# A change to a kernel

A Trainium2 kernel in Tile. Each change is traced through the code before it is run; then its result is given, and at the end why.

## The inputs

From the reference program:

~~~python
D_MODEL = 1024
BATCH = 1
SEQ = 1024
DEPTH = 2
GRID_W = 64
CTX_LEN = 256
D_MIX = D_MODEL
N_GROUPS = 4
GROUP_W = D_MIX // N_GROUPS
NA_HEADS = 4
NA_HEAD_DIM = GROUP_W // NA_HEADS
NA_WIN_R_MAX = 8
NA_WIN_C = 16
POOL_WINDOWS = (2, 4, 8, 16)
POOL_CH = GROUP_W // len(POOL_WINDOWS)
FNO_GROUPS = 4
FNO_CH = GROUP_W // FNO_GROUPS
MLA_HEADS = 4
MLA_NOPE = 64
MLA_ROPE = 32
MLA_V = GROUP_W // MLA_HEADS
MLA_Q_RANK = 256
MLA_KV_RANK = 128
ROPE_BASE = 10000.0
Q_BLOCK = 128
PROJ_SIZES = (GROUP_W, GROUP_W, GROUP_W, GROUP_W, GROUP_W, MLA_Q_RANK, MLA_KV_RANK, MLA_ROPE)
D_IN = 5 * GROUP_W + MLA_Q_RANK + MLA_KV_RANK + MLA_ROPE
N_EXPERTS = 16
EC_CAPACITY_FACTOR = 2
D_EXPERT = 1024
EPS = 1e-6
kernel_name = 'hybrid_diffusion_parallel_head_groups'
~~~

The reference program's inputs, by name, type and shape:

~~~text
x: float32 [1, 1024, 1024]
c: float32 [1, 1024]
ctx: float32 [1, 256, 1024]
c_ctx: float32 [1024]
ada_w: float32 [2, 1024, 6144]
ada_b: float32 [2, 6144]
norm1_g: float32 [2, 1024]
norm2_g: float32 [2, 1024]
w_in: float32 [2, 1024, 1696]
na_bias: float32 [2, 4, 15, 31]
pool_w: float32 [2, 4, 64, 64]
pool_scale: float32 [2, 256]
fno_w: float32 [2, 256, 256]
mla_q_norm: float32 [2, 256]
mla_w_uq: float32 [2, 256, 384]
mla_kv_norm: float32 [2, 128]
mla_w_uk: float32 [2, 128, 256]
mla_w_uv: float32 [2, 128, 256]
grp_norm: float32 [2, 4, 256]
w_out: float32 [2, 1024, 1024]
router_w: float32 [2, 1024, 16]
exp_w_gate: float32 [2, 16, 1024, 1024]
exp_w_up: float32 [2, 16, 1024, 1024]
exp_w_down: float32 [2, 16, 1024, 1024]
final_norm: float32 [1024]
~~~

## The kernel

This version passes the check below. Parts that the changes do not touch are left out, as marked.

~~~python
import itertools
import numpy as np
import concourse.bass as bass
import concourse.tile as tile
from concourse import mybir
from concourse.masks import make_identity
F32 = mybir.dt.float32
F32R = mybir.dt.float32r
I32 = mybir.dt.int32
U32 = mybir.dt.uint32
AF = mybir.ActivationFunctionType
ALU = mybir.AluOpType
AX = mybir.AxisListType
L = 1024
LC = 256
D = 1024
DEPTH = 2
NT = 8
NTC = 2
KT = 8
H = 4
NE = 16
CAP = 128
CAPC = 32
EPS = 1e-6
WIN_C = 16
NEG = -1e30
NWP = 6
NM = 4
# ... lines 30 to 35 stand in the diff
SMALL = ((16, 28), (64, 6), (256, 8), (512, 7))
MLA_SCALE = 96 ** -0.5
C_QA, C_KA, C_VA, C_PL, C_FL, C_QC = 0, 256, 512, 768, 1024, 1280
V_N1, V_N2, V_QN, V_KN, V_GN = 0, 8, 16, 18, 19
V_ROWS = 27
def f32(ap):
    return ap.bitcast(F32)
class Kernel:
    def __init__(self, nc, tc, a, dbg=None):
        self.nc, self.tc, self.a, self.dbg = nc, tc, a, dbg or {}
    def wpage(self, shape, dt=F32, name="wp"):
        return self.sb.tile(shape, dt, name=name, tag="wp", bufs=NWP)
    def half(self, shape, dt=F32, name="hp"):
        return self.sb.tile(shape, dt, name=name, tag="hp", bufs=NHP)
    def small(self, shape, dt=F32, name="sm"):
        n = int(np.prod(shape[1:]))
        size, bufs = next((z, b) for z, b in SMALL if n <= z)
        return self.sb.tile(shape, dt, name=name, tag=f"s{size}", bufs=bufs)
    def b1(self, shape, name="b1"):
        return self.ps.tile(shape, F32, name=name, tag="b1", bufs=8 - NM)
    def m1(self, shape, name="m1"):
        return self.ps.tile(shape, F32, name=name, tag="m1", bufs=NM)
    def split(self, hi, lo, src, scale=None, lo_on=None):
        if scale is None:
            self.nc.scalar.activation(hi, src, AF.Copy)
            (lo_on or self.nc.vector).tensor_tensor(lo, src, f32(hi), ALU.subtract)
        else:
            self.nc.scalar.activation(hi, src, AF.Copy, scale=scale)
            self.nc.vector.scalar_tensor_tensor(lo, src, scale, f32(hi), op0=ALU.mult, op1=ALU.subtract)
    def mm(self, out, l, r, start, stop):
        self.nc.tensor.matmul(out, l, r, start=start, stop=stop)
    def mm3(self, out, lh, ll, rh, rl, start, stop):
        self.mm(out, lh, rh, start, False)
        self.mm(out, lh, rl, False, False)
        self.mm(out, ll, rh, False, stop)
# ... lines 71 to 82 stand in the diff
        nc.vector.tensor_scalar(t, t, -0.5, 1.5, op0=ALU.mult, op1=ALU.add)
        nc.vector.tensor_tensor(out, r, t, ALU.mult)
    def sumsq(self, out, src, width):
        scr = self.scr
        self.nc.scalar.activation(scr[:, :width], src, AF.Square, accum_out=out)
    def brow(self, out, row, width):
        self.nc.sync.dma_start(out, bass.AP(tensor=row.tensor, offset=row.offset, ap=[[0, 128], [1, width]]))
    def setup(self):
        nc, a, cs = self.nc, self.a, self.cst
        self.scr = cs.tile([128, 1024], mybir.dt.bfloat16, name="scr")
        self.mhalf = cs.tile([128, 16], F32, name="mhalf")
        nc.gpsimd.memset(self.mhalf, -0.5)
        self.ident = cs.tile([128, 128], F32, name="ident")
        make_identity(nc, self.ident)
        self.ident2 = cs.tile([128, 64], F32, name="ident2")
        nc.vector.tensor_tensor(self.ident2, self.ident[:, :64], self.ident[:, 64:], ALU.add)
        rows = self.half([128, 128], name="vrows")
        nc.scalar.dma_start(rows, a["vrows"])
        p = self.b1([128, 128])
        self.tr(p, rows)
        self.vec = cs.tile([128, 128], F32, name="vec")
        nc.vector.tensor_copy(self.vec, p)
        self.cc = cs.tile([128, KT, 32], F32, name="cc")
        nc.vector.memset(self.cc, 0.0)
        o = DEPTH * V_ROWS
        for r in range(2):
# ... lines 109 to 116 left out
    def ada(self, i, r, ahead=0):
        nc, a = self.nc, self.a
        p, w = None, {}
        for s in range(KT + ahead):
            if s < KT:
                w[s] = [self.half([128, 1024], name="ada_w") for _ in range(2)]
# ... lines 123 to 138 left out
        nc.vector.tensor_tensor(m, p, b, ALU.add)
# ... lines 140 to 145 left out
    def mod_feature(self, i, m):
# ... lines 147 to 154 left out
        for c in range(2):
            nc.vector.tensor_scalar(f[:, c, 1], f[:, c, 1], 1.0, None, op0=ALU.add)
            nc.vector.tensor_tensor(f[:, c, 1], f[:, c, 1], g, ALU.mult)
# ... lines 158 to 160 left out
    def load_x(self, t):
        x = self.half([128, 1024], name="x")
        self.nc.sync.dma_start(x, self.xin[t * 128:(t + 1) * 128, :])
        return x
    def take_x(self, t):
        if t in self.early:
            return self.early.pop(t)
        if t not in self.xs:
            return self.load_x(t)
        nc, x = self.nc, self.xs.pop(t)
        place, yh, yl = self.extra
        for n in range(2):
# ... lines 173 to 176 left out
            nc.vector.tensor_tensor(x[:, s], p, x[:, s], ALU.add)
        return x
    def normed(self, t0, n):
        xn = []
        ss = self.small([128, 4], name="ss1")
        for t in range(n):
            x = self.take_x(t0 + t)
            self.sumsq(ss[:, t:t + 1], x, 1024)
            xn.append(x)
        r = self.small([128, 4], name="rs1")
        self.rstd(r[:, :n], ss[:, :n], n, 1024)
        for t in range(n):
            self.nc.vector.tensor_scalar(xn[t], xn[t], r[:, t:t + 1], None, op0=ALU.mult)
# ... lines 190 to 195 left out
    def norm1_start(self):
        xn = self.normed(0, 4)
        o = [self.half([128, 2, 512], name="xnT") for _ in range(4)]
        for k in range(KT):
# ... lines 200 to 202 left out
            else:
                self.nc.scalar.activation(dst, p, AF.Copy)
        return o
    def norm1(self, i, side, start, then):
        nc = self.nc
        f = self.modf[i]
        self.hT = [[self.half([128, 1024], F32R, name=f"hT{k}") for k in range(KT)],
                   [self.wpage([128, 2, 1024], F32R, name=f"hTl{k}") for k in range(4)]]
        self.hTc = [self.wpage([128, 8, 256], F32R, name=f"hTc{j}") for j in range(2)]
        for t0, n in GROUPS[i]:
            c = int(t0 >= NT)
            if t0 == 0 and start:
                src = lambda k: start[k // 2][:, k % 2]
            else:
                src = lambda k, xn=self.normed(t0, n): self.normed_T(xn, k)
            for k in range(KT):
                p = src(k)
                y = self.small([128, 512], name="yn")[:, :n * 128]
                nc.scalar.activation(y, p, AF.Identity, bias=f[:, c, 0, k:k + 1], scale=f[:, c, 1, k:k + 1])
# ... lines 222 to 226 left out
            else:
                next(side, None)
# ... lines 229 to 234 left out
    def proj_latent(self, i):
# ... lines 236 to 247 left out
        def tile(t):
# ... lines 249 to 256 left out
            nc.scalar.activation(q[:, t % 2], p[:, :384], AF.Copy)
            nc.vector.tensor_copy(kr[:, t % 2], p[:, 384:])
        return [(load if t == 0 else None, lambda t=t: tile(t)) for t in range(NT + NTC)]
    def proj_va(self, i):
# ... lines 261 to 282 left out
        return [(load if t == 0 else None, lambda t=t: pair(t)) for t in range(0, NT + NTC, 2)]
    def proj_feat(self, i, c0, put, putc):
# ... lines 285 to 294 left out
        def compute(m):
            hi, lo = w[m]
            p = [self.m1([128, 512], name="pF") for _ in range(2)]
# ... lines 298 to 301 left out
            for n in range(2):
                put(m, n * 512, p[n])
            if putc is not None:
# ... lines 305 to 309 left out
    def put_q(self, tiles, alloc):
        def put(m, t0, p):
            for h in (2 * m, 2 * m + 1):
                r, o = (slice(0, 64), slice(64, 128))[::1 - 2 * (h % 2)]
                if t0 == 0:
                    tiles[h] = alloc(h)
                q = tiles[h][:, t0:t0 + p.shape[1]]
                self.nc.scalar.activation(q[r], p[r], AF.Copy, scale=0.125)
                self.nc.vector.scalar_tensor_tensor(q[o], p[r], 0.125, f32(q[r]), op0=ALU.mult, op1=ALU.subtract)
        return put
    def put_k(self, tiles, alloc):
        nc = self.nc
        def put(m, t0, p):
            for h in (2 * m, 2 * m + 1):
                r, o = (slice(0, 64), slice(64, 128))[::1 - 2 * (h % 2)]
                if t0 == 0:
                    tiles[h] = alloc(h)
                hi, lo = [x[:, t0:t0 + p.shape[1]] for x in tiles[h]]
                nc.scalar.activation(hi[r], p[r], AF.Copy)
                nc.vector.tensor_tensor(lo[r], p[r], f32(hi[r]), ALU.subtract)
                nc.scalar.activation(hi[o], p[r], AF.Copy)
                nc.vector.tensor_copy(lo[o], lo[r])
        return put
# ... lines 333 to 338 left out
    def pool_weights(self, i):
# ... lines 340 to 347 left out
        nc.gpsimd.tensor_tensor(w, w, sc.rearrange("p (m f) -> p m f", m=2), ALU.mult)
        return w
    def pool_mix(self, w, us, n, out):
# ... lines 351 to 354 left out
        T = lambda o, x, y: nc.vector.tensor_tensor(o, x, y, ALU.add)
        for m, u in enumerate(us):
# ... lines 357 to 367 left out
            for s, r in ((b1, slice(0, 64)), (b2, hi)):
                nc.vector.scalar_tensor_tensor(o[r], s[r, 8:8 + n], self.pw[r, m, 0:1], u[r, 8:8 + n], op0=ALU.mult,
                                               op1=ALU.subtract)
                for e, lo in ((0, 0), (8, n - 8)):
                    t = self.small([128, 8], name="pled")
                    nc.vector.tensor_tensor(t[r], s[r, 8 + lo:16 + lo], self.pedge[r, m, e:e + 8], ALU.mult)
# ... lines 374 to 382 left out
    def fno_weights(self, i):
# ... lines 384 to 389 left out
        for k in range(2):
# ... lines 391 to 393 left out
            nc.scalar.activation(raw[:, k], p, AF.Copy)
# ... lines 395 to 398 left out
    def fourier(self, i, fl, out):
# ... lines 400 to 402 left out
        for m in range(2):
            nc.vector.tensor_reduce(xa[:, m], fl[m].rearrange("p (t s) -> p s t", s=2), axis=AX.X, op=ALU.add)
# ... lines 405 to 416 left out
        nc.vector.tensor_scalar(nyq, pn, 1.0 / 256, None, op0=ALU.mult)
        U = []
        for s, op in ((0, ALU.add), (1, ALU.subtract)):
# ... lines 420 to 442 left out
        cT = [self.half([128, 1024], name="cT") for _ in range(2)]
        for n in range(2):
# ... lines 445 to 461 left out
            nc.scalar.activation(fs, F[1], AF.Copy)
            j = int(n == 0)
            top = 1024 - 256 * n - j
            for f in range(2):
                nc.vector.tensor_tensor(cT[f][:, cols], F[0][:, f], fs[:, f], ALU.subtract)
                nc.vector.tensor_tensor(cT[f][:, top:768 - 256 * n:-1], F[0][:, f, j:], fs[:, f, j:], ALU.add)
            yield
        for f in range(2):
            nc.vector.tensor_copy(cT[f][:, 512:513], nyq[:, f:f + 1])
        self.untranspose(cT, NT, out)
        yield
    def fourier_ctx(self, i, fl, out):
# ... lines 474 to 490 left out
        cT = self.small([128, 2, 256], name="cTc")
        for f in range(2):
# ... lines 493 to 498 left out
            nc.vector.tensor_copy(cT[:, f], p)
        self.untranspose([cT[:, 0], cT[:, 1]], NTC, out)
    def untranspose(self, cT, n, out):
        for t in range(n):
            p = self.b1([128, 256], name="unT")
            for f in range(2):
                self.tr(p[:, f * 128:(f + 1) * 128], cT[f][:, t * 128:(t + 1) * 128])
            out(t, p)
    def pt_split(self, *args):
        for _ in self.pt_steps(*args):
            pass
    def pt_steps(self, hi, lo, P, nchunk):
        for c0 in range(0, nchunk, 4):
            n = min(4, nchunk - c0)
            p = self.b1([128, 4, 128], name="pT")
            for c in range(n):
                self.tr(p[:, c], P[:, (c0 + c) * 128:(c0 + c + 1) * 128])
            self.split(hi[:, c0:c0 + n], lo[:, c0:c0 + n], p[:, :n])
            yield
# ... lines 518 to 523 left out
    def heads_T(self, o2):
        oT = self.small([128, 256], name="oT")
        self.nc.scalar.activation(oT, o2, AF.Copy)
        return oT
    def inv_sums(self, sums):
        rs = self.small([128, 2], name="rr")
        self.nc.vector.tensor_reduce(rs, sums, axis=AX.X, op=ALU.add)
        self.nc.vector.reciprocal(rs, rs)
        return rs
    def put_heads(self, oT, rs, out):
# ... lines 534 to 537 left out
        for q in range(2):
            nc.scalar.activation(out(q), p[:, q], AF.Copy, scale=rs[:, q:q + 1])
    def pipeline(self, units, side=iter(())):
        n = len(units)
        E = mybir.EngineType
        with self.tc.manual_schedule(engines={E.PE, E.DVE, E.Activation}):
            for s in range(-1, n + 5):
# ... lines 545 to 551 left out
                while todo:
                    todo = [g for g in todo if next(g, self) is not self]
                if s >= 3 and s % 2 and s - 3 < n:
                    units[s - 3].values(0)
                if s >= 4 and not s % 2 and s - 4 < n:
                    units[s - 4].values(1)
                if s >= 5 and s % 2 and s - 5 < n:
                    units[s - 5].finish()
                next(side, None)
            for _ in side:
                pass
    def ctx_units(self, q, k, v, scale, out):
        nc, K = self.nc, self
        class Unit:
            def __init__(u, h, j, first):
                u.h, u.j, u.first = h, j, first or u
            def scores(u):
                u.S = K.b1([128, 256], name="Sc")
                qs = slice(u.j * 128, (u.j + 1) * 128)
                ls, rs = q(u.h), k(u.h)
                for n, (l, r) in enumerate(zip(ls, rs)):
# ... lines 573 to 575 left out
                if scale != 1.0:
                    nc.vector.tensor_scalar(u.nm, u.nm, scale, None, op0=ALU.mult)
                yield
            def exps(u):
                if u.j == 0:
                    u.sums = K.small([128, 2, 1], name="smA")
                u.P = K.small([128, 256], name="Pc")
                nc.scalar.activation(u.P, u.S, AF.Exp, bias=u.nm, scale=scale, accum_out=u.first.sums[:, u.j])
                yield
            def turn(u):
# ... lines 586 to 589 left out
                yield from K.pt_steps(u.first.pch[:, :, qq], u.first.pcl[:, :, qq], u.P, 2)
            def values(u, part):
                if part == 0:
                    u.o2 = K.b1([128, 256], name="oA")
                    u.rs = K.inv_sums(u.sums)
                K.pv1(u.o2, v(u.h)[part], u.pch[:, part], u.pcl[:, part], part == 0, part == 1)
                if part:
                    u.oT = K.heads_T(u.o2)
            def finish(u):
                K.put_heads(u.oT, u.rs, lambda j: out(u.h, j))
# ... lines 600 to 605 left out
    def bias_tables(self, i, h):
# ... lines 607 to 610 left out
        src = bass.AP(tensor=pad.tensor, offset=pad.offset + (i * H + h) * 15 * 128, ap=[[1, 64], [128, 15], [1, 64]])
        nc.sync.dma_start(raw[0:64, 0:15], src)
        nc.sync.dma_start(raw[64:128, 1:16], src)
        for _ in range(4):
            yield
        tt = self.wpage([128, 23, 64], name="tt")
        m = self.cmask[:, None, :].to_broadcast([128, 14, 64])
        nc.gpsimd.tensor_tensor(tt[:, 0:14], raw[:, 1:15, ::-1], m, ALU.add)
# ... lines 619 to 623 left out
    def units_a(self, i, out):
        nc, k = self.nc, self
        class Unit:
# ... lines 627 to 636 left out
            def scores(u):
# ... lines 638 to 641 left out
                u.P = k.half([128, 6 * 128 + 256], name="PA")
# ... lines 643 to 645 left out
                def window(j, S, c):
                    nc.vector.tensor_tensor_reduce(out=u.P[:, c], in0=S, in1=bias[:, c], op0=ALU.add, op1=ALU.max,
                                                   scale=1.0, scalar=-3e38, accum_out=mx[:, j:j + 1])
# ... lines 649 to 661 left out
            def exps(u):
                if u.q == 0:
                    u.sums = k.small([128, 2, 2], name="smA")
                w, P, sm = u.w, u.P, u.first.sums[:, u.q]
                if u.inner:
                    nc.gpsimd.memset(P[:, w:w + 64], 0.0)
                nc.scalar.activation(P[:, u.n * 128:u.n * 128 + 256], u.S[1][:, 256:], AF.Exp, bias=u.nm,
                                     accum_out=sm[:, 1:2])
                yield
                nc.scalar.activation(P[:, :w], P[:, :w], AF.Exp, bias=u.nm, accum_out=sm[:, 0:1])
                yield
            def turn(u):
                if u.q == 0:
                    u.pth, u.ptl = k.wpage([128, 8, 256], F32R, name="pth"), k.wpage([128, 8, 256], F32R, name="ptl")
# ... lines 676 to 682 left out
                yield from k.pt_steps(pth[:, 6:8, qq], ptl[:, 6:8, qq], u.P[:, u.n * 128:], 2)
                yield from k.pt_steps(pth[:, c0:c0 + u.n, qq], ptl[:, c0:c0 + u.n, qq], u.P, u.n)
            def values(u, part):
                ch = [(c, k.vA[(u.c_lo + c) // 2][:, (u.c_lo + c) % 2, u.h]) for c in range(6 if u.inner else 4)]
                ch += [(6 + c, k.vA[4][:, c, u.h]) for c in range(2)]
                n = len(ch) // 2
                if part == 0:
                    u.o2 = k.b1([128, 256], name="oA")
                    u.rs = k.inv_sums(u.sums)
                for j in range(part * n, part * n + n):
                    c, v = ch[j]
                    k.pv1(u.o2, v, u.pth[:, c], u.ptl[:, c], j == 0, j == len(ch) - 1)
                if part:
                    u.oT = k.heads_T(u.o2)
            def finish(u):
                k.put_heads(u.oT, u.rs, lambda q: out(u.h, 2 * u.g + q))
# ... lines 699 to 705 left out
    def rope(self, x, heads, t0, n):
        nc = self.nc
        for half in range(2):
# ... lines 709 to 713 left out
            nc.vector.tensor_tensor(t[0], v1, c, ALU.mult)
            nc.vector.tensor_tensor(t[1], v2, s, ALU.mult)
            nc.vector.tensor_tensor(t[2], v1, s, ALU.mult)
            nc.vector.tensor_tensor(t[3], v2, c, ALU.mult)
            nc.vector.tensor_tensor(v1, t[0], t[1], ALU.subtract)
            nc.vector.tensor_tensor(v2, t[2], t[3], ALU.add)
    def mla_prep(self, i, ctx_q):
# ... lines 721 to 735 left out
        for t0 in range(0, NT + NTC, 2):
            c = t0 == NT
            do_q = ctx_q or not c
            src, kr = self.tokD[t0 // 2]
            src = [src[:, t] for t in range(2)]
            if not c:
                self.rope(kr.rearrange("p t (h d) -> p t h d", h=1), 1, t0, 2)
            rows = [self.half([128, 1024], name="qkvr") for _ in range(2)]
            ss = self.small([128, 2, 2], name="ssD")
            for t in range(2):
                if do_q:
                    self.sumsq(ss[:, 0, t:t + 1], src[t][:, :256], 256)
                self.sumsq(ss[:, 1, t:t + 1], src[t][:, 256:], 128)
            rs = self.small([128, 2, 2], name="rsD")
            if do_q:
                self.rstd(rs[:, 0], ss[:, 0], 2, 256)
            self.rstd(rs[:, 1], ss[:, 1], 2, 128)
            for t in range(2):
                if do_q:
                    nc.vector.tensor_scalar(src[t][:, :256], src[t][:, :256], rs[:, 0, t:t + 1], None, op0=ALU.mult)
                nc.vector.tensor_scalar(src[t][:, 256:], src[t][:, 256:], rs[:, 1, t:t + 1], None, op0=ALU.mult)
            lq = self.half([128, 2, 2, 256], F32R, name="lTq") if do_q else None
            lk = self.small([128, 2, 256], F32R, name="lTkv")
            for kk in range(0 if do_q else 2, 3):
                p = self.b1([128, 256], name="lT")
                for t in range(2):
                    self.tr(p[:, t * 128:(t + 1) * 128], src[t][:, kk * 128:(kk + 1) * 128])
# ... lines 763 to 765 left out
            for t in range(2):
                cs = slice(t * 128, (t + 1) * 128)
                row = rows[t]
                if do_q:
# ... lines 770 to 772 left out
                    nc.scalar.activation(row[:, :384], p, AF.Copy)
# ... lines 774 to 778 left out
                nc.scalar.activation(kv[:, :, :64], p[:, :256].rearrange("p (h d) -> p h d", h=H), AF.Copy)
                nc.gpsimd.tensor_copy(kv[:, :, 64:], kr[:, t, None, :].to_broadcast([128, H, 32]))
                nc.scalar.activation(row[:, 768:], p[:, 256:], AF.Copy)
# ... lines 782 to 784 left out
    def head_T(self, hi, lo, src, c0):
        n = src.shape[1]
        p = self.b1([128, 512], name="hT4")
        for t in range(n):
            self.tr(p[:96, t * 128:(t + 1) * 128], src[:, t, c0:c0 + 96])
# ... lines 790 to 800 left out
    def heads(self, h):
        self.qT[h] = [self.half([128, 1024], F32R, name=f"qT{h}") for _ in range(2)]
        self.kT[h] = [self.half([128, 1024], F32R, name=f"kT{h}") for _ in range(2)]
        q, k = self.pair
        for j in range(2):
            cols = slice(512 * j, 512 * j + 512)
            for dst, src in ((self.kT[h], k[j]), (self.qT[h], q[j])):
                self.head_T(dst[0][:, cols], dst[1][:, cols], src, 96 * (h % 2))
                yield
    def prep_d(self, i, ctx_q):
# ... lines 811 to 814 left out
        nc.sync.dma_start(kc, self.rows(NT, 2, 384, 768))
        yield
        qc = None
        if ctx_q:
            qc = self.half([128, 2, 384], name="qc")
            nc.sync.dma_start(qc, self.rows(NT, 2, 0, 384))
# ... lines 821 to 826 left out
        yield from self.heads(0)
# ... lines 828 to 842 left out
    def units_d(self, i, out):
        nc, k, sc = self.nc, self, MLA_SCALE
        class Unit:
# ... lines 846 to 848 left out
            def scores(u):
# ... lines 850 to 864 left out
                nc.vector.tensor_scalar(u.nm, u.nm, sc, None, op0=ALU.mult)
                yield
            def exps(u):
# ... lines 868 to 870 left out
                u.P = k.half([128, 1024], name="PA")
                u.Pc = k.small([128, 256], name="Pc")
                for j, P in enumerate((u.P[:, :512], u.P[:, 512:], u.Pc)):
                    nc.scalar.activation(P, u.S[j], AF.Exp, bias=u.nm, scale=sc, accum_out=sm[:, j:j + 1])
                    yield
            def turn(u):
                if u.q == 0:
                    u.pth, u.ptl = k.wpage([128, 8, 256], F32R, name="pth"), k.wpage([128, 8, 256], F32R, name="ptl")
# ... lines 879 to 882 left out
                yield from k.pt_steps(f.pth[:, :, qq], f.ptl[:, :, qq], u.P, 8)
                yield from k.pt_steps(f.pch[:, :, qq], f.pcl[:, :, qq], u.Pc, 2)
            def values(u, part):
                if part == 0:
                    u.o2 = k.b1([128, 256], name="oA")
                    u.rs = k.inv_sums(u.sums)
                for c in range(5 * part, 5 * part + 5):
                    ph, pl = (u.pth[:, c], u.ptl[:, c]) if c < 8 else (u.pch[:, c - 8], u.pcl[:, c - 8])
                    k.pv1(u.o2, k.vD[c // 2][:, c % 2, u.h], ph, pl, c == 0, c == 9)
                if part:
                    u.oT = k.heads_T(u.o2)
            def finish(u):
                k.put_heads(u.oT, u.rs, lambda q: out(u.h, 2 * u.g + q))
                u.done(u.h, 2 * u.g + 1)
        units = []
        for h in range(H):
            for g in range(4):
                for q in range(2):
                    units.append(Unit(h, g, q, units[-1] if q else None))
        return units
    def load_wout(self, i, ahead=2):
        self.wo = []
        raw = {}
        for s in range(KT + ahead):
            if s < KT:
                raw[s] = self.half([128, 1024], name="wor")
                self.nc.sync.dma_start(raw[s], self.a["w_out"][i, s * 128:(s + 1) * 128, :])
            k = s - ahead
            if k >= 0:
                hi = self.half([128, 1024], F32R, name="woh")
                lo = self.half([128, 1024], F32R, name="wol")
                o = i * V_ROWS + V_GN + k
                r = raw.pop(k)
                self.nc.gpsimd.tensor_scalar(r, r, self.vec[:, o:o + 1], None, op0=ALU.mult)
# ... lines 917 to 922 stand in the diff
        nc.gpsimd.memset(rw, 0.0)
        nc.sync.dma_start(rw[:, :, :16], a["router_w"][i].rearrange("(k p) e -> p k e", p=128))
# ... lines 925 to 931 stand in the diff
            self.mod_row(b2, i, 3, c)
            self.mod_row(a2, i, 4, c)
            g2 = self.half([128, 1024], name="g2")
# ... lines 935 to 969 stand in the diff
            late = t >= n * 2 - 2
            (nc.vector if late else nc.gpsimd).tensor_tensor(x, x, mg, ALU.add)
            nc.sync.dma_start(self.xacc[row, :], x)
# ... lines 973 to 979 stand in the diff
            for k4 in range(2):
                tp = self.b1([128, 4, 128], name="h2p")
                for k in range(4):
                    self.tr(tp[:, k], mg[:, (4 * k4 + k) * 128:(4 * k4 + k + 1) * 128])
# ... lines 984 to 997 stand in the diff
                for _ in range(ROUNDS):
                    next(side, None)
            self.router(rw, h2T, self.affTc if P == 4 else affT[:, P // 2, (P % 2) * 256:(P % 2) * 256 + 256])
            if P in (1, 3):
                for _ in side:
                    pass
                side = self.topk(affT[:, P // 2], CAP, P // 2)
        if i + 1 < DEPTH:
            for _ in self.ada(i + 1, 0, ahead=2):
                next(side, None)
        for _ in side:
            pass
    def router(self, rw, h2T, dst):
        nc = self.nc
        p = self.b1([128, 256], name="lg")
        for k in range(KT):
            s = 32 * (k % 4)
            nc.tensor.matmul(p[s:s + 32], rw[:, k], h2T[:, k], start=(k < 4), stop=(k >= 4), tile_position=(0, s))
        part = self.small([128, 256], name="lpart")
        nc.scalar.activation(part, p, AF.Copy)
        lg = self.b1([128, 2, 16], name="lgs")
        for j in range(2):
            self.mm(lg[:, j], part[:, j * 128:(j + 1) * 128], self.rsel, True, True)
        mx = self.small([128, 2], name="lmx")
        nc.vector.tensor_reduce(mx, lg, axis=AX.X, op=ALU.max)
        e = self.small([128, 2, 16], name="lex")
        nc.vector.tensor_tensor(e, lg, mx[:, :, None].to_broadcast([128, 2, 16]), ALU.subtract)
        nc.scalar.activation(e, e, AF.Exp)
        nc.vector.tensor_reduce(mx, e, axis=AX.X, op=ALU.add)
        nc.vector.reciprocal(mx, mx)
        nc.vector.tensor_tensor(e, e, mx[:, :, None].to_broadcast([128, 2, 16]), ALU.mult)
# ... lines 1029 to 1031 left out
        nc.scalar.activation(dst, p[:16], AF.Copy)
# ... lines 1033 to 1061 left out
    def choose(self):
# ... lines 1063 to 1067 left out
        nc.vector.tensor_scalar(i1, i1, float(L // 2), None, op0=ALU.add)
        d = self.small([16, CAP], name="chd")
        nc.vector.tensor_tensor(d, i0, ri, ALU.subtract)
        nc.vector.tensor_tensor(d, d, m, ALU.mult)
        nc.vector.tensor_tensor(d, d, ri, ALU.add)
        nc.vector.tensor_tensor(m, v0, r1, ALU.max)
        return self.columns(m, d)
    def choose_ctx(self):
        nc = self.nc
        for _ in self.topk(self.affTc, CAPC, 2):
            pass
# ... lines 1079 to 1081 left out
        for j in range(4):
            s = slice(32 * j, 32 * j + 32)
            nc.vector.tensor_scalar(fi[:, s], f0, 4.0, float(4 * L + j), op0=ALU.mult, op1=ALU.add)
            nc.vector.tensor_copy(vals[:, s], v)
        return self.columns(vals, fi)
    def moe(self, i, with_ctx):
        nc, a = self.nc, self.a
        last = i == DEPTH - 1
        def weights():
# ... lines 1091 to 1096 left out
            for n, w in enumerate(order):
                for k2 in range(4):
                    raw = self.wpage([128, 2, 1024], name="ewr")
# ... lines 1100 to 1106 left out
        ready = [next(stream) for _ in range(AHEAD[i])]
# ... lines 1108 to 1132 left out
        def prep_x(st):
            sh, sl = [self.half([128, 8, 128], F32R, name="xs") for _ in range(2)]
            self.pt_split(sh, sl, st["xg"], 8)
# ... lines 1136 to 1138 left out
        def gemm(xT, xc, pc):
            p = [self.m1([128, 512], name="moeP") for _ in range(2)]
            sh, sl = xT
            late = []
            for k in range(KT):
                hi, lo, raw = ready.pop(0)
                late.append((k, raw))
# ... lines 1146 to 1148 left out
                if xc is not None and len(late) == CXB:
                    for kk, r in late:
# ... lines 1151 to 1154 left out
                    late = []
                ready.extend(itertools.islice(stream, 1))
            return p
        def gate_up(e, st, nxt):
# ... lines 1159 to 1164 left out
            if nxt is not None:
                prep_x(nxt)
            pu = gemm(st["x"], xc, cx[:, 1] if with_ctx else None)
            for n in range(2):
                s = slice(n * 512, (n + 1) * 512)
                nc.vector.tensor_tensor(g[:, s], pu[n], g[:, s], ALU.mult)
            st["g"] = g
            if with_ctx:
                gc = self.small([128, 256], name="egc")
                nc.scalar.activation(gc, cx[:, 0], AF.Silu)
                nc.vector.tensor_tensor(gc, cx[:, 1], gc, ALU.mult)
                st["gc"] = gc
        def prep_h(st):
            hh, hl = [self.half([128, 8, 128], F32R, name="ehs") for _ in range(2)]
            self.pt_split(hh, hl, st["g"], 8)
# ... lines 1180 to 1182 left out
        def down(e, st):
# ... lines 1184 to 1186 left out
            for n in range(2):
                s = slice(n * 512, (n + 1) * 512)
                nc.vector.scalar_tensor_tensor(y[:, s], p[n], gal[:, e:e + 1], gt2[:, s], op0=ALU.mult, op1=ALU.mult)
            if e == NE - 1:
                yh, yl = [self.half([128, 1024], F32R, name="eyp") for _ in range(2)]
# ... lines 1192 to 1195 left out
            if e < NE - 1 or not last:
                nc.gpsimd.indirect_dma_start(out=self.xacc, in_=y, in_offset=None, compute_op=ALU.add,
                                             out_offset=bass.IndirectOffsetOnAxis(ap=idl[:, e:e + 1], axis=0))
            if with_ctx:
                yc = self.small([128, 256], name="eyc")
                nc.vector.scalar_tensor_tensor(yc, cx, gac[:, e:e + 1], gt2q, op0=ALU.mult, op1=ALU.mult)
                nc.gpsimd.indirect_dma_start(out=xq, out_offset=bass.IndirectOffsetOnAxis(ap=idc[:, e:e + 1], axis=0),
                                             in_=yc, in_offset=None, compute_op=ALU.add)
        cur, prev = gather(0), None
        prep_x(cur)
        for e in range(NE):
# ... lines 1207 to 1213 left out
            if prev is not None:
# ... lines 1215 to 1217 left out
        self.xin = self.xacc
        self.xs = {t: self.load_x(t) for t in range(NT)}
# ... lines 1220 to 1227 left out
    def final(self):
# ... lines 1229 to 1231 left out
        tiles = {}
        for t0 in range(0, NT + 2, 2):
            if t0 < NT:
                ss = self.small([128, 2], name="ss1")
                tiles[t0] = ss, [self.take_x(t0 + t) for t in range(2)]
                for t in range(2):
                    self.sumsq(ss[:, t:t + 1], tiles[t0][1][t], 1024)
            if t0:
                ss, xs = tiles.pop(t0 - 2)
                r = self.small([128, 2], name="rs1")
                self.rstd(r, ss, 2, 1024)
                for t, x in enumerate(xs):
                    if t == 0:
                        nc.vector.scalar_tensor_tensor(x, x, r[:, :1], fn, op0=ALU.mult, op1=ALU.mult)
                    else:
                        nc.scalar.activation(x, x, AF.Copy, scale=r[:, 1:])
                        nc.gpsimd.tensor_tensor(x, x, fn, ALU.mult)
                    nc.sync.dma_start(a["out"][(t0 - 2 + t) * 128:(t0 - 1 + t) * 128, :], x)
    def tap(self, name, fn):
        if name in self.dbg:
            fn(self.dbg[name])
    def layer(self, i, stop=None):
        nc, a = self.nc, self.a
        last = i == DEPTH - 1
        rows = L if last else L + LC
        self.xacc = self.dr.tile([rows, D], F32, name=f"xacc{i}")
        self.hrow = self.dr.tile([rows, D], F32, name=f"hrow{i}")
        self.cat = self.dr.tile([rows, D], F32, name=f"cat{i}")
        def keep(g, t0):
            def put(t, p):
                o = self.small([128, 256], name="og")
                nc.scalar.activation(o, p, AF.Copy)
                r0 = (t0 + t) * 128
                nc.sync.dma_start(self.cat[r0:r0 + 128, g * 256:(g + 1) * 256], o)
            return put
        def keep_heads(g, t0, n, one=False):
            o = {}
            per = 8 if one else min(n, 4)
            def put(h, t):
                j = t // per
                if j not in o:
                    o[j] = (self.wpage if one else self.half if n > 2 else self.small)([128, per, 256], name="oh")
                return o[j][:, t % per, h * 64:(h + 1) * 64]
            def done(h, t):
                if h == H - 1 and t % 2:
# ... lines 1277 to 1282 stand in the diff
        if i == 0:
            start = self.norm1_start()
            chunks[0][0]()
            for _ in self.ada(0, 0):
                pass
            self.tables()
        ada = (x for r in (1, 2) for x in self.ada(i, r, ahead=2))
        self.norm1(i, ada, start, chunks[0][0] if i else lambda: None)
        cp = nc.scalar.activation
        fl, pu, puc = {}, {}, {}
        flc = None if last else self.small([128, 2, 256], name="flc")
        def put_fl(m, t0, p):
            if t0 == 0:
                fl[m] = self.half([128, 1024], name="fl")
            cp(fl[m][:, t0:t0 + 512], p, AF.Copy)
        def put_pl(m, t0, p):
            if t0 == 0:
                pu[m] = self.pool_buf(L)
            cp(pu[m][:, 8 + t0:8 + t0 + 512], p, AF.Copy)
        def put_plc(m, t0, p):
            puc[m] = self.pool_buf(LC)
            cp(puc[m][:, 8:8 + LC], p, AF.Copy)
        qa, ka, qac, kac = {}, {}, {}, {}
        kept = {}
        def kc_alloc(h):
            if h % 2 == 0:
                kept["k"] = self.half([128, 2, 2, 256], F32R, name="kAc")
# ... lines 1310 to 1317 left out
        chunks += self.proj_feat(i, C_FL, put_fl, ctx(lambda m, t0, p: cp(flc[:, m], p, AF.Copy)))
# ... lines 1319 to 1322 left out
        def four():
            self.fw = self.fno_weights(i)
            yield
            yield from self.fourier(i, fl, keep(2, 0))
            if not last:
                self.fourier_ctx(i, flc, keep(2, NT))
            yield
        def pool():
            pw = self.pool_weights(i)
            yield
            yield from self.pool_mix(pw, [pu[0], pu[1]], L, keep(1, 0))
            if not last:
                yield from self.pool_mix(pw, [puc[0], puc[1]], LC, keep(1, NT))
        mla, fo, po = self.mla_prep(i, not last), four(), pool()
        side = {1: mla, 2: mla, 4: mla, 6: mla, 8: mla, 9: mla, 10: fo, 11: fo, 12: fo, 14: fo, 15: fo, 16: fo, 17: po,
                18: po, 19: po, 20: po}
        for n, (_, compute) in enumerate(chunks):
# ... lines 1340 to 1342 left out
            next(ada, None)
            if n in side:
                next(side[n], None)
        for g in (ada, mla, fo, po):
            for _ in g:
                pass
        self.qA, self.kA, self.kAc = qa, ka, kac
        self.mixers(i, last, keep_heads, qac)
        for g, nm in enumerate("abcd"):
            self.tap(f"{nm}{i}", lambda d: nc.sync.dma_start(d, self.cat[:L, g * 256:(g + 1) * 256]))
            if not last:
                self.tap(f"{nm}c{i}", lambda d: nc.sync.dma_start(d, self.cat[L:, g * 256:(g + 1) * 256]))
# ... lines 1355 to 1359 left out
        if stop == "merge":
            return
        self.moe(i, not last)
        self.tap(f"x2_{i}", lambda d: nc.sync.dma_start(d, self.xacc[:d.shape[0]]))
    def mixers(self, i, last, keep_heads, qc):
        self.tabs = {}
        units = []
        def add(make, put_done):
            put, done = put_done
            start = len(units)
            for u in make(put):
                u.done = done
                units.append(u)
            return start
        if not last:
            add(lambda put: self.ctx_units(lambda h: (qc[h],) * 2, lambda h: self.kAc[h],
                                           lambda h: [self.vA[4][:, c, h] for c in range(2)], 1.0, put),
                keep_heads(0, NT, NTC))
        a0 = add(lambda put: self.units_a(i, put), keep_heads(0, 0, NT))
        d0 = len(units)
        if not last:
            def q(h):
                x = self.qTc[h // 2][:96, h % 2]
                return x[:, 0], x[:, 0], x[:, 1]
            def k(h):
                x = self.kTc[h // 2][:96, h % 2]
# ... lines 1386 to 1392 stand in the diff
            self.load_pair(h2)
            yield
# ... lines 1395 to 1401 stand in the diff
            while s < len(units) + 5 or live:
                live += [g for t, g in side if max(t, 0) == s]
                for g in list(live):
                    if next(g, self) is self:
                        live.remove(g)
                s += 1
                yield
        self.pipeline(units, steps())
    def run(self, stop=None):
        tc = self.tc
        with tc.tile_pool(name="cst", bufs=1) as self.cst, tc.tile_pool(name="sb", bufs=1) as self.sb, \
                tc.tile_pool(name="ps", bufs=1, space=bass.MemoryType.PSUM) as self.ps, \
                tc.tile_pool(name="dr", bufs=1, space=bass.MemoryType.DRAM) as self.dr:
            self.modf = {}
            self.mods = [self.dr.tile([2, 6 * D], F32, name=f"mods{i}") for i in range(DEPTH)]
            self.xin, self.xs, self.early = self.a["x"], {}, {}
            for t in range(4):
                self.early[t] = self.load_x(t)
            self.setup()
            for i in range(DEPTH):
                self.layer(i, stop if stop and stop[1] is None else (stop[0] if stop and stop[1] == i else None))
                if stop and stop[1] == i:
                    return
            self.final()
def constants():
    t = np.arange(L)
# ... lines 1428 to 1431 left out
    tiles = lambda x: x.reshape(8, 128, 16).transpose(1, 0, 2).reshape(128, 128)
    tab = [tiles(np.cos(ang)), tiles(np.sin(ang))]
# ... lines 1434 to 1454 left out
    ch = np.zeros((128, 2, 128))
    for s, f in enumerate((np.cos, np.sin)):
        for b in range(2):
            ch[64 * b:64 * b + 64, s, 64 * b:64 * b + 64] = f(a64)
    k["k_chan"] = ch
# ... lines 1460 to 1472 left out
def arrays_of(inputs):
    f = {n: np.ascontiguousarray(v) for n, v in inputs.items()}
    pad = np.zeros((DEPTH, H, 15, 128), np.float32)
    pad[:, :, :, 48:79] = f.pop("na_bias")[:, :, :, ::-1]
    f["na_pad"] = pad
    f["x"] = np.concatenate([f["x"][0], f.pop("ctx")[0]])
# ... lines 1479 to 1490 left out
def kernel(**inputs):
    import concourse.bacc as bacc
    from concourse.bass_utils import run_bass_kernel_spmd
# ... lines 1494 to 1501 left out
~~~

## The check

Each version is built for the chip and then run in the instruction-level simulator with its race detector on. The run must end, and the outputs must be finite and agree with the reference within bounds. A version can fail by a data race, a semaphore race, a deadlock, NaN or inf, wrong values, a read of memory that it has not written, or a refusal by the build. The simulator fills memory that was never written with NaN and refuses most reads of bytes that still belong to an earlier tile. Tile gives a tile its slot at its first write; tiles of one tag take their slots in the order in which the code first writes them, while other ready work may be reordered; a deadlock over slots is found when the kernel is built. The race detector takes semaphore waits and drains, with what follows from them, as order. Queue order serves between TensorE's matmuls and transposes, except in the row-tile case below; on another engine it does not order a compute instruction's write after an earlier compute instruction's read, whatever the distance. It also counts as data races, when nothing orders them, two engines on one PSUM bank and 32-partition quadrant, reads included; two matmuls from different row tiles of one tiling mode into one bank and quadrant; and two Pool instructions in which different Q7 cores both read or both write the same 16 partitions, the cores being counted from each operand's start partition. A wait on an engine's compute instruction covers its earlier compute instructions. Most reads of SBUF or PSUM bytes last written under another tensor's name are refused, padding included.

## Change 1, to the kernel above

~~~diff
--- before.py
+++ after.py
@@ -30,6 +30,9 @@
 WOUT = 20
 AHEAD = (4, 12)
 ROUNDS = 4
+LAG = 4
+LAG2 = 2
+LATEPOOL = False
 GROUPS = ((0, 4), (4, 4), (8, 2)), ((0, 2), (2, 2), (4, 4), (8, 2))
 CXB = 4
 NHP = 31
@@ -71,12 +74,17 @@
     def tr(self, out, src):
         p = src.shape[0]
         self.nc.tensor.transpose(out, src, self.ident[:p, :p])
-    def rstd(self, out, ss, n, width):
+    def rstd(self, out, ss, n, width, pool=False):
         nc = self.nc
         v = self.small([128, 16], name="rs_v")[:, :n]
         nc.vector.tensor_scalar(v, ss, 1.0 / width, EPS, op0=ALU.mult, op1=ALU.add)
         r = self.small([128, 16], name="rs_r")[:, :n]
-        nc.gpsimd.tensor_tensor(r, v, self.mhalf[:, :n], ALU.pow)
+        if pool:
+            nc.gpsimd.tensor_tensor(r, v, self.mhalf[:, :n], ALU.pow)
+        else:
+            s = self.small([128, 16], name="rs_s")[:, :n]
+            nc.scalar.activation(s, v, AF.Sqrt)
+            nc.vector.reciprocal(r, s)
         t = self.small([128, 16], name="rs_t")[:, :n]
         nc.vector.tensor_tensor(t, r, r, ALU.mult)
         nc.vector.tensor_tensor(t, t, v, ALU.mult)
@@ -917,6 +925,41 @@
                 self.split(hi, lo, r, lo_on=self.nc.gpsimd)
                 self.wo.append((hi, lo))
             yield
+    def prep(self, P, d=None):
+        nc = self.nc
+        ct = self.wpage([128, 2, 1024], name="ct")
+        w = 768 if d else 1024
+        nc.sync.dma_start(ct[:, :, :w], self.cat[2 * P * 128:(2 * P + 2) * 128, :w].rearrange("(t p) f -> p t f", p=128))
+        if d:
+            for _ in range(LAG):
+                yield
+        ss = self.small([128, 2, 4], name="ssM")
+        src = [[ct[:, t, g * 256:(g + 1) * 256] for g in range(4)] for t in range(2)]
+        for t in range(2):
+            for g in range(w // 256):
+                self.sumsq(ss[:, t, g:g + 1], src[t][g], 256)
+        if d:
+            for _ in range(LAG2):
+                yield
+            o = next(iter(d.values()))
+            for t in range(2):
+                src[t][3] = o[:, t]
+                self.sumsq(ss[:, t, 3:], src[t][3], 256)
+        rs = self.small([128, 2, 4], name="rsM")
+        self.rstd(rs.rearrange("p a b -> p (a b)"), ss.rearrange("p a b -> p (a b)"), 8, 256, d is not None)
+        for t in range(2):
+            for g in range(4):
+                v = ct[:, t, g * 256:(g + 1) * 256]
+                if d:
+                    nc.vector.tensor_scalar(v, src[t][g], rs[:, t, g:g + 1], None, op0=ALU.mult)
+                else:
+                    nc.scalar.activation(v, v, AF.Copy, scale=rs[:, t, g:g + 1])
+            self.cT[2 * P + t] = [self.half([128, 8, 128], F32R, name="cT") for _ in range(2)]
+            yield from self.pt_steps(*self.cT[2 * P + t], ct[:, t], 8)
+        for t in range(2):
+            x = self.wpage([128, 2, 1024], name="xm")
+            nc.sync.dma_start(x[:, 0], self.xin[(2 * P + t) * 128:(2 * P + t + 1) * 128, :])
+            self.xm[2 * P + t] = x
     def merge(self, i, with_ctx):
         nc, a = self.nc, self.a
         rw = self.small([128, KT, 32], name="rw")
@@ -925,7 +968,7 @@
         affT = self.half([16, 2, L // 2], name="affT")
         self.top = {}
         self.affTc = self.small([16, LC], name="affTc")
-        vecs, cT, xs = {}, {}, {}
+        vecs = {}
         def vectors(c):
             gt1, a2, b2 = [self.half([128, 1024], name=nm) for nm in ("gt1", "a2", "b2v")]
             self.mod_row(gt1, i, 2, c)
@@ -935,35 +978,17 @@
             self.brow(g2, a["norm2_g"][i], 1024)
             nc.vector.scalar_tensor_tensor(a2, a2, 1.0, g2, op0=ALU.add, op1=ALU.mult)
             vecs[c] = gt1, a2, b2
-        def prep(P):
-            ct = self.wpage([128, 2, 1024], name="ct")
-            nc.sync.dma_start(ct, self.cat[2 * P * 128:(2 * P + 2) * 128].rearrange("(t p) f -> p t f", p=128))
-            ss = self.small([128, 2, 4], name="ssM")
-            for t in range(2):
-                for g in range(4):
-                    self.sumsq(ss[:, t, g:g + 1], ct[:, t, g * 256:(g + 1) * 256], 256)
-            rs = self.small([128, 2, 4], name="rsM")
-            self.rstd(rs.rearrange("p a b -> p (a b)"), ss.rearrange("p a b -> p (a b)"), 8, 256)
-            for t in range(2):
-                for g in range(4):
-                    v = ct[:, t, g * 256:(g + 1) * 256]
-                    nc.scalar.activation(v, v, AF.Copy, scale=rs[:, t, g:g + 1])
-                cT[2 * P + t] = [self.half([128, 8, 128], F32R, name="cT") for _ in range(2)]
-                self.pt_split(*cT[2 * P + t], ct[:, t], 8)
-                x = self.wpage([128, 2, 1024], name="xm")
-                nc.sync.dma_start(x[:, 0], self.xin[(2 * P + t) * 128:(2 * P + t + 1) * 128, :])
-                xs[2 * P + t] = x
         def mix(t, h2T):
             gt1, a2, b2 = vecs[int(t >= NT)]
             row = slice(t * 128, (t + 1) * 128)
             p = [self.m1([128, 512], name="mixp") for _ in range(2)]
-            ch, cl = cT.pop(t)
+            ch, cl = self.cT.pop(t)
             for k in range(KT):
                 for m in range(2):
                     ws = slice(m * 512, (m + 1) * 512)
                     self.mm3(p[m], ch[:, k], cl[:, k], self.wo[k][0][:, ws], self.wo[k][1][:, ws], k == 0,
                              k == KT - 1)
-            x, mg = [xs[t][:, j] for j in range(2)]
+            x, mg = [self.xm[t][:, j] for j in range(2)]
             for m in range(2):
                 ws = slice(m * 512, (m + 1) * 512)
                 nc.vector.tensor_tensor(mg[:, ws], p[m], gt1[:, ws], ALU.mult)
@@ -973,7 +998,7 @@
             s2 = self.small([128, 1], name="ss1")
             self.sumsq(s2, x, 1024)
             r2 = self.small([128, 1], name="rs1")
-            self.rstd(r2, s2, 1, 1024)
+            self.rstd(r2, s2, 1, 1024, LATEPOOL and late)
             nc.vector.scalar_tensor_tensor(mg, x, r2, a2, op0=ALU.mult, op1=ALU.mult)
             (nc.vector if late else nc.gpsimd).tensor_tensor(mg, mg, b2, ALU.add)
             nc.sync.dma_start(self.hrow[row, :], mg)
@@ -984,14 +1009,14 @@
                 s = slice((t % 2) * 128, (t % 2) * 128 + 128)
                 nc.scalar.activation(h2T[:, 4 * k4:4 * k4 + 4, s], tp, AF.Copy)
         n = 5 if with_ctx else 4
-        prep(0)
         vectors(0)
         side = iter(())
         for P in range(n):
             if P + 1 < n:
                 if P + 1 == 4:
                     vectors(1)
-                prep(P + 1)
+                for _ in self.prep(P + 1):
+                    pass
             h2T = self.wpage([128, 8, 256], name="h2T")
             for t in (2 * P, 2 * P + 1):
                 mix(t, h2T)
@@ -1277,6 +1302,7 @@
                     r0 = (t0 + t - 1) * 128
                     nc.sync.dma_start(self.cat[r0:r0 + 256, g * 256:(g + 1) * 256].rearrange("(t p) f -> p t f", p=128),
                                       o[t // per][:, t % per - 1:t % per + 1])
+            put.tiles = o
             return put, done
         start = None
         chunks = self.proj_latent(i)
@@ -1386,7 +1412,8 @@
                 return x[:, 0], x[:, 1], x[:, 0]
             add(lambda put: self.ctx_units(q, k, lambda h: [self.vD[4][:, c, h] for c in range(2)], MLA_SCALE, put),
                 keep_heads(3, NT, NTC))
-        d1 = add(lambda put: self.units_d(i, put), keep_heads(3, 0, NT, True))
+        keep_d = keep_heads(3, 0, NT, True)
+        d1 = add(lambda put: self.units_d(i, put), keep_d)
         for _ in self.bias_tables(i, 0):
             pass
         def pair(h2):
@@ -1395,7 +1422,8 @@
         side = [(a0 + 8 * h - 9, self.bias_tables(i, h)) for h in range(1, H)]
         side += [(d0 - 18, self.prep_d(i, not last)), (d1 + 6, pair(1))]
         side += [(d1 + 8 * h - 6, self.heads(h)) for h in range(1, H)]
-        side += [(d1 + WOUT, self.load_wout(i))]
+        self.cT, self.xm = {}, {}
+        side += [(d1 + WOUT, self.load_wout(i)), (d1 + 30 - LAG - LAG2, self.prep(0, keep_d[0].tiles))]
         def steps():
             s = 0
             live = []
~~~

### Trace

1. The diff, hunk by hunk.
- Constants: `LAG = 4`, `LAG2 = 2`, `LATEPOOL = False`.
- `rstd`: new flag `pool`, default False. The default path adds tile `rs_s` (tag s16, 28 slots), a ScalarE `Sqrt` and a VectorE `reciprocal` in place of the Pool `pow`.
- New method `prep(P, d)`, a generator: `ct` and `xm` (tag wp, `NWP = 6`), `ssM`, `rsM` (s16), four `cT` (tag hp, `NHP = 31`), PSUM `pT` (tag b1, 8 - 4 = 4 slots). It reads `self.cat` and `self.xin`.
- `merge`: local `cT`, `xs` and `prep` go; `mix` reads `self.cT`, `self.xm`.
- `mix`: `rstd` gets `LATEPOOL and late`, always False.
- `merge` loop: `prep(0)` removed; `prep(P + 1)` is drained at once.
- `keep_heads`: `put.tiles = o`.
- `mixers`: `keep_d` is named; `prep(0, keep_d[0].tiles)` joins `side` at step `d1 + 24`.

2. The new `rstd` path. `v` is written by VectorE, `s` by ScalarE, `r` by VectorE, each in full over `[:, :n]` before its read, all fp32 in SBUF. The Trainium skill ("ScalarE: Activation LUTs") warns that the sqrt table has a loose error budget, with 58 ULP measured at worst on [1,2). The following lines `t = r*r*v`, `-0.5*t + 1.5`, `out = r*t` are a Newton step, which squares an error near 1e-5 down below fp32 rounding. Each call holds at most four s16 tiles out of 28.

3. `if d:` tests a dict. The body of `prep` runs at the first `next`, at side step `d1 + 24`. `o[0]` is created by the first `put`, in `finish` of unit `d1` at `s = d1 + 5`. The dict is filled by then, so `w = 768`.

4. Timing. `pipeline` runs `s` from -1 and calls `next(side)` at the end of each trip, so side step σ runs at the end of trip `s = σ - 1`. Write D for `d1`; there are 32 units, n = D + 32. `finish` runs on odd `s` for unit `s - 5`, so pair leaders are even and D is even.
- Side D+24 (trip D+23): `ct` load, first yield. Yields two to four: sides D+25 to D+27.
- Side D+28 (trip D+27): six `sumsq`, then a yield; side D+29 the second yield.
- Side D+30 (trip D+29): reads `o[:, t]`, `rstd`, scaling, `cT[0]`, first `pt_steps` yield.
- Sides D+31 to D+33: the other three transposition groups. Side D+34 (trip D+33): both `xm` loads.

5. Is `o[:, 0:2]` complete at that read? Unit index is 8h + 2g + q. Heads 0 to 3 with g = 0 lead at D, D+8, D+16, D+24 and finish at trips D+5, D+13, D+21, D+29. Trip D+29 calls `units[s - 5].finish()` before `next(side, None)`. All 256 columns of t = 0, 1 are thus written in program order before `sumsq(ss[:, t, 3:], src[t][3], 256)`, with no trip to spare. Columns 0:768 of `cat` rows 0:256 were stored by `keep(1)`, `keep(2)` and group A, all earlier, and Tile tracks the DRAM tile. `ct[:, t, 768:]` is not loaded, but `tensor_scalar(v, src[t][3], ...)` writes it before `pt_steps` reads it. `ss` gets 6 + 2 = 8 columns before `rstd`. No unwritten read here.

6. Tag wp, six slots, near the end of the pipeline. Long-lived holders: `oh` (`self.wpage` because `one`), held until `done(3, 7)` at trip D+35; now `ct`, first written at trip D+23 and read until trip D+32. Each unit pair takes `pth`, `ptl` in `turn` of its leader u and holds them through `values(1)` at trip u+4. The trip of `turn` is in lines left out; it lies before `values(0)` at u+3 for both members, so the leader turns at u+1 or u+2.
- If at u+2: pair u+2 writes at trip u+4, in the `todo` part, before `values(1)` of pair u. Two pairs overlap: 4 slots.
- If at u+1: pair u holds u+1 to u+4, pair u+2 holds u+3 to u+6. Again 4 slots.
So `oh` + `ct` + 4 = 6 at the overlaps, exactly the limit. When a third pair starts, at u+5 or u+6, pair u has been released at u+4.

7. Other wp holders in trips D+23 to D+32? `load_wout` uses `half`; `heads` uses `half`. The tiles of `load_pair`, `vD` and, but for `qc` (`half`), `prep_d` are in lines left out. One printed fact bounds those of `load_pair`: `heads(3)` starts at side D+18 with four yields, so `self.pair` has its last reader at side D+21, trip D+20, before `ct` is written. Nothing printed makes a seventh holder.

8. The `xm` loads at trip D+33, written after the last read of `ct`. Last pair is u = D+30 (held to D+34); pair D+28 is released at D+32. Holders: `oh`, two of pair D+30, two `xm` = 5, or 6 with `ct` still draining. Placing both loads after the `t` loop keeps them from overlapping two pairs; inside the loop the count would have reached 7.

9. Tag hp, 31 slots. `load_wout` runs sides D+20 to D+29 and ends holding 16 tiles, with up to 3 raw in flight. Head 3 holds `qT`, `kT`: 4. `PA` from `exps` to `turn`: 2 or 3. At side D+30 the raws are consumed; `cT` adds 2, then 4 at side D+32. Printed total: at most 16 + 4 + 3 + 4 = 27. `vD` has five tiles (`vD[0..4]`), tag not printed. If hp, the earlier passing peak was 16 + 3 + 4 + 3 + 5 = 31 at most; the new count at side D+32 (trip D+31) is at most 16 + 4 + 5 + 4 + PA, which leaves 2 for `PA`, as the last units drain. Tight; the printed lines show no overflow.

10. Tag b1. `pT` is written by four transposes and read by `split` within the same step, after the trip's own work. A wait for a slot depends on readers of older b1 tiles: `o2` is held one trip, `S` tags are in lines left out. `heads` already takes one b1 per side step in these same trips, released the same way, and `prep` adds no more than one per step, never alongside `heads`. `split` has ScalarE then VectorE on one bank, ordered through `f32(hi)`.

11. Pool neighbours. `prep(0)` uses `pow` on `v` and `mhalf`, both starting at partition 0, as do the `load_wout` Pool instructions, so each core keeps its own 16 partitions. `scr` writes by ScalarE are tile-tracked.

12. `merge`. At P = 0: `xm` ×2, then `ct`, `xm` ×2, `h2T` = 6, with `oh` released after its stores, which need nothing from `merge`. `xm` now follows the last read of `ct`, so the peak does not rise. `self.xm`, `self.cT` are reset per layer, and `self.xin` still names the layer input.

13. Weighing. No certain fault appears. The riskiest new access is the read of `o[:, t]` at side D+30, closed by `finish()` preceding `next(side, None)` in trip D+29. The remaining risk is a slot deadlock under `manual_schedule`, since wp sits at six of six and hp near 31, partly on unprinted lines. The forecast is a pass.

Verdict before the run: it passes the check (chance of passing: 62 in 100).

### Result

The version passed the check.

## Why change 1 passed

A near version read memory that it had not written, or went out of bounds:

~~~text
RuntimeError: Attempt to read data for sbuf tensor oh_5536 (id: 810) accessed memory that's potentially conflicting with
  - pth_5220 (line 50, 
~~~

From that version to this one:

~~~diff
--- before.py
+++ after.py
@@ -33,5 +33,5 @@
 LAG = 4
 LAG2 = 2
-LATEPOOL = True
+LATEPOOL = False
 GROUPS = ((0, 4), (4, 4), (8, 2)), ((0, 2), (2, 2), (4, 4), (8, 2))
 CXB = 4
@@ -1424,5 +1424,5 @@
         side += [(d1 + 8 * h - 6, self.heads(h)) for h in range(1, H)]
         self.cT, self.xm = {}, {}
-        side += [(d1 + WOUT, self.load_wout(i)), (d1 + 29 - LAG - LAG2, self.prep(0, keep_d[0].tiles))]
+        side += [(d1 + WOUT, self.load_wout(i)), (d1 + 30 - LAG - LAG2, self.prep(0, keep_d[0].tiles))]
         def steps():
             s = 0
~~~

The riskiest access is `src[t][3] = o[:, t]` with `sumsq(ss[:, t, 3:], src[t][3], 256)` in `prep`, which reads all 256 columns of `oh` for t = 0, 1. The rule: Tile orders a read only after writes traced before it, so the last writer must be traced first.

Columns 192:256 (`h * 64` for head 3) are written in `finish()` of unit `d1 + 24`, at trip `s = d1 + 29`. `prep` starts at side step `d1 + 30 - LAG - LAG2` = `d1 + 24` and yields 4 + 2 times. The read is traced at side step `d1 + 30`, the `next(side, None)` that ends trip `d1 + 29`, just after that `finish()`.

The near version starts at `d1 + 29 - LAG - LAG2`, so the read is traced at the end of trip `d1 + 28`, one trip before head 3's write. The other line that differs, `LATEPOOL`, only picks the `rstd` path in `mix` for the last two tiles and touches no `oh`. The message fits: a read of `oh_5536` meets bytes of `pth_5220`. Both use tag `wp`, so the unwritten columns, 192:256 by the count above, still belong to an earlier holder of the slot; the message does not name the reader. On a chip stale values would likely enter the norm (not run). The pass is a simulator result only.

The trace in hindsight. Steps 4 and 5 decided it: the read at side D+30 follows `finish()` in trip D+29, "with no trip to spare", which the near version's failure one step earlier bears out.

Step 10 is false in "`heads` already takes one b1 per side step in these same trips": `heads(3)` takes b1 at sides D+18 to D+21, `prep` at D+30 to D+33.

Steps 6, 7, 9 and 10 rested on left-out lines (the trip of `turn`, the tags of `vD`, `load_pair` and `S`); step 4 inferred that D is even. Step 8's "would have reached 7" is not run. The build settles the slot doubts for wp, hp and b1: no deadlock.

To carry over. When a side generator is moved into a software pipeline and reads a tile that the pipeline fills in parts, count its start step plus its yields against the trip of the last writer, and check which comes first within that trip.
